# A change to a kernel

A Trainium2 kernel in raw Bass. Each change is traced through the code before it is run; then its result is given, and at the end why.

## The inputs

From the reference program:

~~~python
D_MODEL = 1024
BATCH = 1
SEQ = 256
DEPTH = 2
N_MIXERS = 2
N_POOL_LAYERS = (DEPTH + 1) // 2
N_ATTN_LAYERS = DEPTH // 2
ALPHA = (2.0 * DEPTH) ** 0.25
BETA = (8.0 * DEPTH) ** -0.25
LN_EPS = 1e-5
POOL_WINDOWS = (2, 4, 8, 16)
N_GROUPS = len(POOL_WINDOWS)
GROUP_W = D_MODEL // N_GROUPS
HEAD_DIM = 64
N_HEADS = D_MODEL // (2 * HEAD_DIM)
V_DIM = 2 * HEAD_DIM
D_ATTN = N_HEADS * V_DIM
Q_BLOCK = 128
NUM_BUCKETS = 32
MAX_EXACT = NUM_BUCKETS // 2
MAX_DISTANCE = 128
D_FF = ((int(math.ceil(8 * D_MODEL / 3)) + 255) // 256) * 256
DEPTH_2 = 1
N_HEADS_A = 8
N_HEADS_B = 8
D_A = N_HEADS_A * HEAD_DIM
D_B = N_HEADS_B * HEAD_DIM
N_IDX_HEADS = 8
IDX_DIM = 64
D_RNN = 512
N_RNN_BLOCKS = 8
RNN_BLOCK = D_RNN // N_RNN_BLOCKS
CONV_WIDTH = 4
LRU_C = 8.0
D_FF_2 = 4 * D_MODEL
MOBA_BLOCK = 256
MOBA_TOPK = 3
DSA_MAX_TOPK = 256
N_BUCKETS = 32
N_BRANCHES = 3
N_ATTN_HEADS = N_HEADS_A + N_HEADS_B
EPS = 1e-6
NEG = -1e30
D_IN = sum(IN_SPLITS)
_drawn_inputs = setup_inputs
def setup_inputs(seed=0):
    out = dict(first_inputs(seed))
    for name, value in second_inputs(seed + 1).items():
        if name != "x":
            out[name + "_2"] = value
    return out
def setup_inputs(seed=0):
    import zlib
    import numpy as np
    out = dict(_drawn_inputs(seed))
    spreads = {}
    factors = {'pool_scale': 4.373, 'subln_g': 5.042, 'b_r_2': 8.0, 'b_i_2': 6.576}
    for name, (base, spread) in spreads.items():
        noise = np.random.default_rng([zlib.crc32(name.encode()), seed]).standard_normal(out[name].shape)
        drawn = base * np.exp(spread * noise) if base else spread * noise
        out[name] = __import__('jax').numpy.asarray(drawn.astype(out[name].dtype))
    for name, factor in factors.items():
        out[name] = (out[name] * factor).astype(out[name].dtype)
    return out
~~~

## The kernel

This version passes the check below. Parts that the changes do not touch are left out, as marked.

~~~python
import math
from contextlib import ExitStack
import numpy as np
import concourse.bass as bass
from concourse import mybir
F32 = mybir.dt.float32
F32R = mybir.dt.float32r
ALU = mybir.AluOpType
ACT = mybir.ActivationFunctionType
P = 128
SEQ = 256
NT = SEQ // P
D = 1024
# ... lines 14 to 16 left out
DEPTH = 2
ALPHA = (2.0 * DEPTH) ** 0.25
LN_EPS = 1e-5
EPS = 1e-6
WINDOWS = (2, 4, 8, 16)
NG = len(WINDOWS)
REACH = max(WINDOWS)
HEADS = 8
DH = 64
# ... lines 26 to 30 left out
CT = D_RNN // P
# ... lines 32 to 35 left out
SM = DH ** -0.5
# ... lines 37 to 65 left out
U_MLP = U_WO2 + 4
U_END = U_MLP + 2 * NCH2
# ... lines 68 to 85 left out
        started += step_of(unit) is not None
        turns.append((unit, apply, score))
    assert applied == scored == started == A_END
    return turns
TURNS = mixer_turns()
# ... lines 91 to 96 stand in the diff
    COPIED[_u] = len(COPIED)
CHUNKS = [(0, 0), (0, 1), (1, 0), (1, 1), (0, 2), (1, 2)]
ROWS = {}
_row = 0
for _name, _n in (("conv_b_2", 4), ("b_r_2", 4), ("b_i_2", 4), ("lru_lambda_2", 4), ("conv_w_2", 16),
                  ("subln_g", 1)):
    ROWS[_name] = (_row, _n)
    _row += _n
NROWS = _row
# ... lines 106 to 114 left out
def pool_matrices():
    m = np.zeros((P, NG, P + REACH + P), np.float32)
    for g, w in enumerate(WINDOWS):
        full = np.zeros((SEQ, SEQ), np.float32)
        for t in range(SEQ):
            full[max(0, t + 1 - w):t + 1, t] = np.float32(1.0) / np.float32(min(t + 1, w))
        full -= np.eye(SEQ, dtype=np.float32)
# ... lines 122 to 129 left out
def build(nc, t, out):
    with ExitStack() as ctx:
        def sb(name, shape, dt=F32):
            return ctx.enter_context(nc.sbuf_tensor(name, shape, dt))
        def sem(name):
            return ctx.enter_context(nc.semaphore(name))
# ... lines 136 to 138 left out
        x = sb("x_rows", [P, NT, D])
        x_both = sb("x_both", [P, KT, 2 * SEQ], F32R)
        x_hi, x_lo = x_both[:, :, 0:SEQ], x_both[:, :, SEQ:2 * SEQ]
        table = sb("table", [P, 16, SEQ])
        gb = sb("gb", [P, 3, D])
        ident = sb("ident", [P, P])
        causal = sb("causal", [P, SEQ])
        par = sb("par", [P, NROWS])
# ... lines 147 to 150 left out
        e_lam = sb("e_lam", [P, 2])
        sub_gain = sb("sub_gain", [P, 1])
        wi_t = sb("wi_t", [KI_COLS, SEQ])[DH:KI_COLS, :]
        wi_s = sb("wi_s", [P, NT, IDX_HEADS])
        stats = sb("stats", [P, NT, 2, 6])
        mv = sb("mv", [P, NT, 2])
        vareps = sb("vareps", [P, 16])
        rstd = sb("rstd", [P, 16])
# ... lines 159 to 164 left out
        arena = sb("arena", [P, 13728])
        arena_r = sb("arena_r", [P, 6144 + 160], F32R)[:, 160:]
        def view(at, *dims):
            n = int(np.prod(dims))
            v = arena[:, at:at + n]
# ... lines 170 to 172 left out
                v = v.rearrange("p (a b c) -> p a b c", a=dims[0], b=dims[1])
            return v
        ffn_e, ffn_t, ffn_h = view(0, 512), view(512, 512), view(1024, 512)
        gate_sum, up_sum = (view(1536 + 512 * i, 2, 256) for i in range(2))
        h_hi, h_lo = ([arena_r[:, at + 1024 * j:at + 1024 * j + 512].rearrange("p (a b) -> p a b", a=2)
# ... lines 178 to 184 stand in the diff
        nbuf = view(10240, NT, D)
        v1, o1 = view(0, NT, D), view(2048, NT, D)
        qk = [view(4096 + 512 * i, 2, SEQ) for i in range(2)]
        o_hi, o_lo = (arena_r[:, 2048 * i:2048 * i + 2048].rearrange("p (h t) -> p h t", h=HEADS) for i in range(2))
        logit, prob_e, prob, prob_t = view(5120, 2, 384), view(5888, 2, 384), view(6656, 2, 384), view(7424, 2, 384)
        v_a, v_b = view(0, NT, 512), view(1024, NT, 512)
        qi, ki, dots = view(2048, 4, SEQ), view(3072, SEQ), view(3328, 2, 384)
# ... lines 192 to 194 left out
        xc, conv, yc, wri = view(9344, CT, 260), view(10384, CT, SEQ), view(11408, CT, SEQ), view(12432, 2, CT, P)
        gr, gi, ra, rt = (view(4096 + 1024 * i, CT, SEQ) for i in range(4))
        rq, gl = view(12432, CT, SEQ), view(8192, CT, SEQ)
        head_scr, sq_scr = view(10240, NT, P), view(8192, NT, D)
        merged, sig, prod = view(0, KT, SEQ), view(2048, 4, SEQ), view(3072, 4, SEQ)
        banks8 = ctx.enter_context(nc.psum_tensor("bank", [P, 8, 512], F32))
        bank = [banks8[:, i, :] for i in range(8)]
# ... lines 202 to 218 left out
        x_in = [sem(f"x_in{i}") for i in range(NT)]
        small_in = sem("small_in")
        row_in = sem("row_in")
# ... lines 222 to 228 left out
        set_done = sem("set_done")
        wri_zero = sem("wri_zero")
        pe_start = sem("pe_start")
# ... lines 232 to 234 left out
        pool_copied = sem("pool_copied")
        pool_scaled = sem("pool_scaled")
        mixed = sem("mixed")
        rows_done = sem("rows_done")
# ... lines 239 to 241 left out
        rstd_ready = sem("rstd_ready")
        ss_ready = sem("ss_ready")
# ... lines 244 to 249 left out
        psum_open = sem("psum_open")
        seeded = sem("seeded")
        scale_in = sem("scale_in")
        scale_spread = sem("scale_spread")
        scale_copied = sem("scale_copied")
# ... lines 255 to 258 left out
        small_read = sem("small_read")
# ... lines 260 to 286 left out
        yc_rounded = sem("yc_rounded")
        y_ready = sem("y_ready")
        gate_act = sem("gate_act")
        p_read = sem("p_read")
# ... lines 291 to 296 stand in the diff
            return slice(h * 512, (h + 1) * 512)
        def col(name, k=0):
            at = ROWS[name][0] + k
            return par[:, at:at + 1]
        SMALL = 16 * 4
        def cols(name, k):
            at = ROWS[name][0] + k
            return par[:, at:at + 4]
# ... lines 305 to 308 left out
        def load(eng, unit, slot, parts, waits=True):
# ... lines 310 to 319 left out
        def load_heads(eng, unit, w, q0, k0):
            dst = part(raw, unit % SLOTS, KT)
            load(eng, unit, unit % SLOTS, [(dst[:, :, h * P:(h + 1) * P], by_rows(w, 0, KT, c, P))
                                           for h, c in enumerate((q0, k0))])
        def load_ffn(eng, f, between=None):
# ... lines 325 to 345 left out
        def load_mlp(eng):
# ... lines 347 to 358 left out
            load_unit(eng, U_END - 1, by_rows(down, DFF2 // P - 2, 2, 0, D))
        @block.sync
        def _(eng):
            eng.dma_start(pool_m, t["c_pool"]).then_inc(pool_m_in, 16)
            for i in range(NT):
                eng.dma_start(x[:, i, :], t["x"][i * P:(i + 1) * P, :]).then_inc(x_in[i], 16)
# ... lines 365 to 367 left out
            def load_ln0():
                for r, name in enumerate(("ln_mix_g", "ln_mix_b")):
                    src = t[name].rearrange("a b -> (a b)")[0:D]
                    eng.dma_start(gb[:, r, :], src.partition_broadcast(P)).then_inc(ln0_in, 16)
# ... lines 372 to 398 left out
                for j in range(2):
                    load_unit(eng, U_GATE + 3 * c + j, by_rows(w, 0, KT, O_GT + b * D + of_half * 512 + j * 256, 256))
                load_unit(eng, U_GATE + 3 * c + 2,
                          by_rows(t[("w_pa_2", "w_pb_2", "w_pc_2")[b]], 0, 4, of_half * 512, 512))
# ... lines 403 to 412 stand in the diff
            return nc.tensor.matmul(*a, skip_group_check=True, **k)
        def three(out_, w, w_rest, a, a_rest, start, stop):
            mm(out_, w, a, start=start, stop=False)
            mm(out_, w, a_rest, start=False, stop=False)
            return mm(out_, w_rest, a, start=False, stop=stop)
        def project(slot, outs, hi, lo, nk=KT):
            whi, wlo = (part(w, slot, nk) for w in (w_hi, w_lo))
            for j, o in enumerate(outs):
# ... lines 421 to 424 left out
        def apart(banks, w, cols, ks, first):
            for j, b in enumerate(banks):
                for k in ks:
                    last = mm(b[:, 0:cols], w[:, k, j * P:(j + 1) * P], x_both[:, k, 0:cols],
                              start=(first and k == 0), stop=(not first and k == KT - 1))
            return last
        def project_apart(slot, banks, narrow_first=False, between=None):
            turns = [(part(w_hi, slot, KT), 2 * SEQ), (part(w_lo, slot, KT), SEQ)]
            if narrow_first:
                turns.reverse()
            for n, (w, cols) in enumerate(turns):
# ... lines 436 to 439 left out
        def first_apart(eng, unit, rounds, banks):
            whi, wlo = (part(w, unit % SLOTS, KT) for w in (w_hi, w_lo))
            eng.wait_ge(hi_done, 2 * unit + 2)
            for h in range(2):
                eng.wait_ge(x_ready, 4 * rounds + 2 * h + 2)
                apart(banks, whi, 2 * SEQ, range(4 * h, 4 * h + 4), True)
            eng.wait_ge(lo_done, unit + 1)
            return apart(banks, wlo, SEQ, range(KT), False)
        def first_project(eng, unit, rounds):
            whi, wlo = (part(w, unit % SLOTS, KT) for w in (w_hi, w_lo))
            eng.wait_ge(lo_done, unit + 1)
            for h in range(2):
                eng.wait_ge(x_ready, 4 * rounds + h + 3)
                for j, o in enumerate(two4):
# ... lines 454 to 458 left out
        def row_phase(eng, unit, rounds, begin):
            for j in range(begin, 2):
# ... lines 461 to 463 left out
                rows((unit + j) % SLOTS, acc, x_hi, x_lo, 2 * j, 2, D, False, False).then_inc(unit_done, 1)
# ... lines 465 to 483 left out
        def last_pair(eng, unit, first, second, ready=None, between=None):
# ... lines 485 to 502 left out
        def quarter_done(eng, phase, units, i, h):
            if (i, h) == (NT - 1, 1):
                eng.wait_ge(unit_done, units)
            else:
                eng.wait_ge(rows_done, 3 * phase + 2 * i + h + 1)
        acc = [[bank[0][:, :], bank[1][:, :]], [bank[2][:, :], bank[3][:, :]]]
# ... lines 509 to 541 left out
        def pe_ffn(eng, f, rounds):
# ... lines 543 to 554 left out
            def down(i, unit, slot):
                eng.wait_ge(lo_done, unit + 1)
                eng.wait_ge(h_ready, i + (f * NCH + 1))
                rows(slot, acc, h_hi[0], h_lo[0], 0, 2, D, False, False).then_inc(unit_done, 1)
# ... lines 559 to 563 left out
            eng.wait_ge(seeded, 8 + 8 * f)
# ... lines 565 to 575 left out
        def pe_mlp(eng):
# ... lines 577 to 586 left out
            def down(i, unit, slot):
                eng.wait_ge(lo_done, unit + 1)
                eng.wait_ge(m_ready, i + 1)
                rows(slot, acc, h_hi[0], h_lo[0], 0, 2, D, False, False).then_inc(unit_done, 1)
# ... lines 591 to 605 left out
            eng.wait_ge(lo_done, U_END - 1)
# ... lines 607 to 664 left out
        def pe_mixer(eng):
            score_unit = {step_of(u): u for u in range(U_QI, U_GATE)}
            for unit, apply, score_step in TURNS:
# ... lines 668 to 690 left out
                if U_VA <= unit < U_MOBA:
                    if unit == U_VA:
                        eng.wait_ge(proj_copied, COPIED[U_KI] + 1)
                        for i in range(NT):
                            last = nc.tensor.transpose(bank[5][:, IDX_HEADS * i:IDX_HEADS * (i + 1)],
                                                       wi_t[:, i * P:(i + 1) * P], ident[DH:KI_COLS, DH:KI_COLS])
# ... lines 697 to 703 left out
        def pe_gates(eng):
# ... lines 705 to 707 left out
            for m in range(2):
                for c in range(CT):
                    last = mm(bank[2 * m + c // 2][:, (c % 2) * 256:(c % 2) * 256 + 256], wri[:, m, c, :],
# ... lines 711 to 728 left out
                    eng.wait_ge(y_ready, 1)
                b = CHUNKS[c][1]
                project(unit % SLOTS, [bank[6 + j // 2][:, (j % 2) * 256:(j % 2) * 256 + 256] for j in range(4)],
                        y_hi[:, b], y_lo[:, b], nk=4).then_inc(unit_done, 1)
# ... lines 733 to 750 stand in the diff
                for k in range(KT):
                    b, o, g = bank[4 + k // 2], (k % 2) * 256, k // 2
                    last = mm(b[:, o + dst:o + dst + src.stop - src.start], x[:, i, k * P:(k + 1) * P],
# ... lines 754 to 770 stand in the diff
                        eng.wait_ge(pool_copied, g + 1)
                        if g % 2 == 0:
                            eng.wait_ge(pool_scaled, g // 2 + 1)
                    if g % 2 == 0:
                        eng.wait_ge(seeded, 2 * i + g // 2 + 1)
                    for k in range(2):
                        last = mm(acc[i][g // 2][:, (g % 2) * 256:(g % 2) * 256 + 256],
# ... lines 778 to 781 left out
            eng.wait_ge(small_read, 3)
# ... lines 783 to 788 left out
            rows(U_V % SLOTS, acc, x_hi, x_lo, 0, 2, D, True, False, (0,),
                 lambda: pe_norm(eng, V_NORM, x, ((1, 0), (1, 1))))
            eng.wait_ge(x_ready, 4 * V_NORM + 2)
            rows(U_V % SLOTS, acc, x_hi, x_lo, 0, 2, D, True, False, (1,)).then_inc(unit_done, 1)
            for j in range(1, 4):
# ... lines 794 to 796 left out
                rows((U_V + j) % SLOTS, acc, x_hi, x_lo, 2 * j, 2, D, False, j == 3).then_inc(unit_done, 1)
            def open_tile(i):
                eng.wait_ge(logits_read, HEADS - 1 + i)
                for h in range(2):
                    last = mm(acc[i][h], o_hi[:, 0, 0:P], arena_r[:, 0:512], start=True, stop=True)
                last.then_inc(psum_open, 1)
# ... lines 803 to 820 left out
            def wo_rows(j, i, between=None):
                return rows((U_WO + j) % SLOTS, acc, o_hi, o_lo, 2 * j, 2, D, False, False, (i,), between, 0)
            eng.wait_ge(lo_done, U_WO + 1)
            eng.wait_ge(seeded, 10)
# ... lines 825 to 831 left out
            eng.wait_ge(seeded, 12)
# ... lines 833 to 844 left out
            eng.wait_ge(seeded, 20)
# ... lines 846 to 852 left out
        def round_unit(eng, unit, slot, landed, fresh=False, indexer=False):
# ... lines 854 to 861 left out
            for h in range(2):
                c = slice(h * UW // 2, (h + 1) * UW // 2)
                nc.scalar.activation(w_hi[slot][:, c], raw[slot][:, c], ACT.Copy).then_inc(hi_done, 1)
        def rest_unit(eng, unit, slot, indexer=False):
# ... lines 866 to 882 left out
        def s_pair(eng, p):
            eng.wait_ge(n_turned, 4 * O_NORM + p + 1)
            nc.scalar.activation(o_hi[:, 2 * p:2 * p + 2, :], bank[7][:, :].rearrange("p (h t) -> p h t", h=2),
                                 ACT.Identity, scale=sub_gain[:, 0:1]).then_inc(x_rounded, 1)
        def s_seed_tile(eng, i, factor):
            for h in range(2):
                nc.scalar.activation(acc[i][h], x[:, i, half(h)], ACT.Copy, scale=factor).then_inc(seeded, 1)
        def s_round(eng, ev, i, h):
            count, b = quarter(ev, i, h)
            eng.wait_ge(n_turned, count)
            nc.scalar.activation(x_hi[:, 4 * h:4 * h + 4, i * P:(i + 1) * P],
                                 b[:, :].rearrange("p (k t) -> p k t", k=4), ACT.Copy).then_inc(x_rounded, 1)
        def s_rounds(eng, ev, tiles=range(NT)):
# ... lines 896 to 898 left out
        def s_seed(eng, n, factor):
            for i in range(NT):
                for h in range(2):
                    eng.wait_ge(n_ready, n + 2 * i + h + 1)
                    nc.scalar.activation(acc[i][h], x[:, i, half(h)], ACT.Copy, scale=factor).then_inc(seeded, 1)
        hidden_rows = ffn_h.rearrange("p (a b) -> p a b", a=2)
        def s_ffn(eng, f):
            u0 = U_FFN[f]
            def tanh_of(i):
                eng.wait_ge(gate_read, i + (f * NCH + 1))
                nc.scalar.activation(ffn_e.rearrange("p (a b) -> p a b", a=2), gate_sum, ACT.Tanh,
                                     scale=0.5).then_inc(tanh_done, 1)
            def round_h(i, before, buf=0):
# ... lines 912 to 914 left out
                nc.scalar.activation(h_hi[buf], hidden_rows, ACT.Copy).then_inc(h_rounded, 1)
# ... lines 916 to 934 left out
        def s_mlp(eng):
            def round_h(i, before, buf=0):
# ... lines 937 to 939 left out
                nc.scalar.activation(h_hi[buf], hidden_rows, ACT.Copy).then_inc(m_rounded, 1)
# ... lines 941 to 982 left out
        def s_copy_unit(eng, unit):
            eng.wait_ge(unit_done, unit + 1)
            both = bank[5 if unit in BANK5 else 4][:, :].rearrange("p (a b) -> p a b", a=2)
            if unit == U_KI:
                nc.scalar.activation(wi_t, bank[4][DH:KI_COLS, 0:SEQ], ACT.Copy)
                nc.scalar.activation(ki[0:DH, :], bank[4][0:DH, 0:SEQ], ACT.Copy)
                nc.scalar.activation(ki[DH:P, :], bank[4][0:DH, 0:SEQ], ACT.Copy).then_inc(proj_copied, 1)
# ... lines 990 to 998 left out
            nc.scalar.activation(dst, both, ACT.Copy).then_inc(proj_copied, 1)
# ... lines 1000 to 1033 left out
        def s_merged(eng, h):
            eng.wait_ge(merged_ready, h + 1)
            nc.scalar.activation(x_hi[:, 4 * h:4 * h + 4, :], merged[:, 4 * h:4 * h + 4, :],
                                 ACT.Identity, scale=0.5).then_inc(merged_rounded, 1)
        def s_gates(eng):
            for c in range(6):
                for j in range(3):
                    s_split(eng, U_GATE + 3 * c + j + 2)
                    if (c, j) == (0, 0):
                        eng.wait_ge(ri_ready, 1)
                        for m, o, f, k in ((0, gr, ACT.Exp, -1.0), (1, gi, ACT.Tanh, 0.5)):
                            for n in range(CT):
                                src = bank[2 * m + n // 2][:, (n % 2) * 256:(n % 2) * 256 + 256]
                                last = nc.scalar.activation(o[:, n, :], src, f, scale=k,
# ... lines 1048 to 1050 left out
                        for i in range(NT):
                            for h in range(2):
                                nc.scalar.activation(acc[i][h], x[:, i, half(h)], ACT.Copy).then_inc(seeded, 1)
                        eng.wait_ge(proj_copied, len(COPIED))
                        nc.scalar.activation(gl, yc, ACT.Square).then_inc(gelu_sq, 1)
                    if (c, j) == (1, 2):
                        eng.wait_ge(ri_sig, CT)
                        for n in range(CT):
                            nc.scalar.activation(rt[:, n, :], gr[:, n, :], ACT.Tanh, scale=lru_c[:, n:n + 1])
                            nc.scalar.activation(ra[:, n, :], gr[:, n, :], ACT.Exp, scale=lru_c[:, n:n + 1])
                            last = nc.scalar.activation(rq[:, n, :], gr[:, n, :], ACT.Exp,
                                                        scale=lru_c[:, CT + n:CT + n + 1])
                        last.then_inc(lru_act, 1)
                        eng.wait_ge(gelu_z, 1)
                        nc.scalar.activation(gl, gl, ACT.Tanh, scale=GELU_B).then_inc(gelu_t, 1)
                    if (c, j) == (2, 2):
                        eng.wait_ge(lru_u2, 1)
                        nc.scalar.activation(rt, rt, ACT.Sqrt, scale=-0.25).then_inc(lru_root, 1)
                    if (c, j) == (4, 0):
                        eng.wait_ge(yc_ready, 1)
                        nc.scalar.activation(y_hi[:, 2], yc, ACT.Copy).then_inc(yc_rounded, 1)
# ... lines 1072 to 1074 left out
                    if j < 2:
# ... lines 1076 to 1078 left out
                        nc.scalar.activation(sig[:, 2 * j:2 * j + 2, :],
                                             bank[4 + j][:, :].rearrange("p (a b) -> p a b", a=2),
                                             ACT.Tanh, scale=0.5).then_inc(gate_act, 1)
            s_merged(eng, 1)
        def s_rms(eng, n, tiles=range(NT)):
            for i in tiles:
                for h in range(2):
                    if n == 0:
                        eng.wait_ge(z_ready, 2 * i + h + 1)
                        src = x[:, i, half(h)]
                    else:
                        quarter_done(eng, 2 + n, U_MLP if n == 1 else U_END, i, h)
                        src = acc[i][h]
                    nc.scalar.activation(sq_scr[:, i, half(h)], src, ACT.Square,
# ... lines 1093 to 1123 stand in the diff
            s_ffn(eng, 0)
            eng.wait_ge(unit_done, U_V - 2)
            s_round(eng, V_NORM, 0, 0)
            s_split(eng, U_V + 1)
            s_round(eng, V_NORM, 0, 1)
            s_rounds(eng, V_NORM, (1,))
            eng.wait_ge(v_start, 1)
            nc.scalar.activation(sp[:, 2, :], sp[:, 1, :], ACT.Exp, scale=-1.0).then_inc(s_link, 1)
# ... lines 1132 to 1137 left out
            for i in range(NT):
                for h in range(2):
                    last = nc.scalar.activation(v1[:, i, h * 512:(h + 1) * 512], acc[i][h], ACT.Copy)
# ... lines 1141 to 1151 left out
            eng.wait_ge(psum_open, 2)
            s_seed_tile(eng, 0, ALPHA)
            s_softmax(eng, HEADS - 1)
            eng.wait_ge(psum_open, 3)
            s_seed_tile(eng, 1, ALPHA)
# ... lines 1157 to 1167 left out
            def scaled(i):
                eng.wait_ge(rstd_ready, 13 + i)
                for h in range(2):
                    eng.wait_ge(zg_ready, 2 * i + h + 1)
                    nc.scalar.activation(nbuf[:, i, half(h)], nbuf[:, i, half(h)], ACT.Identity,
                                         scale=rstd[:, i:i + 1]).then_inc(n_ready, 1)
# ... lines 1174 to 1183 left out
                s_split(eng, U_WO2 + j + 2)
            s_rms(eng, 1, (0,))
            s_split(eng, U_MLP + 1)
            s_rms(eng, 1, (1,))
            eng.wait_ge(unit_done, U_MLP)
# ... lines 1189 to 1194 stand in the diff
            def __call__(self, ins):
                self.n += 1
                ins.then_inc(self.s, 1)
                self.eng.wait_ge(self.s, self.n)
        V = nc.vector
        TILE_COLS = (slice(0, P), slice(P, 384))
        TABLE_COLS = (slice(P, SEQ), slice(0, SEQ))
        BACKWARDS = (slice(P - 1, None, -1), slice(SEQ - 1, None, -1))
        var_count = [0]
        def variance(out_cols, src, factor, eps):
            V.tensor_scalar(vareps[:, out_cols], src, factor, eps, ALU.mult, ALU.add).then_inc(var_ready, 1)
# ... lines 1206 to 1213 left out
        def v_pair_low(eng, p):
            eng.wait_ge(x_rounded, 4 * O_NORM + p + 1)
            h = slice(2 * p, 2 * p + 2)
            V.scalar_tensor_tensor(o_lo[:, h, :], bank[7][:, :].rearrange("p (h t) -> p h t", h=2), sub_gain[:, 0:1],
                                   o_hi[:, h, :].bitcast(F32), ALU.mult, ALU.subtract).then_inc(x_ready, 1)
        def v_statistics(eng, link, i, done):
            for h in range(2):
                done(i, h)
                ins = V.bn_stats(stats[:, i, h, :], acc[i][h])
# ... lines 1223 to 1225 left out
        def v_rows(eng, link, i, n, ready):
            for h in range(2):
                last = V.scalar_tensor_tensor(x[:, i, half(h)], acc[i][h], mv[:, i, 0:1], gb[:, 0, half(h)],
                                              ALU.subtract, ALU.mult)
            link(last)
            eng.wait_ge(rstd_ready, n)
            for h in range(2):
                V.scalar_tensor_tensor(x[:, i, half(h)], x[:, i, half(h)], rstd[:, i:i + 1], gb[:, 1, half(h)],
                                       ALU.mult, ALU.add).then_inc(ready, 1)
# ... lines 1235 to 1250 left out
        def v_merged_low(eng, h):
            eng.wait_ge(merged_rounded, h + 1)
            k = slice(4 * h, 4 * h + 4)
            V.scalar_tensor_tensor(x_lo[:, k, :], merged[:, k, :], 0.5, x_hi[:, k, :].bitcast(F32),
                                   ALU.mult, ALU.subtract).then_inc(x_ready, 2)
        def rms_variance(eng, link, n_rms, i):
            eng.wait_ge(ss_ready, 4 * n_rms + 2 * i + 2)
            link(V.tensor_tensor(sumsq[:, i, 2:3], sumsq[:, i, 0:1], sumsq[:, i, 1:2], ALU.add))
            return variance(slice(i, i + 1), sumsq[:, i, 2:3], 1.0 / D, EPS)
        def v_rms_rows(eng, i, n, row, in_psum):
            eng.wait_ge(rstd_ready, n)
            for h in range(2):
                src = acc[i][h] if in_psum else x[:, i, half(h)]
                V.scalar_tensor_tensor(nbuf[:, i, half(h)], src, rstd[:, i:i + 1], gb[:, row, half(h)],
                                       ALU.mult, ALU.mult).then_inc(n_ready, 1)
# ... lines 1266 to 1268 left out
        def v_ffn(eng, f):
# ... lines 1270 to 1273 left out
            def silu(i):
                eng.wait_ge(tanh_done, i + (f * NCH + 1))
                V.scalar_tensor_tensor(ffn_t, ffn_e, 1.0, gate_sum.rearrange("p a b -> p (a b)"), ALU.add,
                                       ALU.mult).then_inc(silu_done, 1)
# ... lines 1278 to 1318 left out
        def v_mlp(eng):
            def square(i, unit, fresh=False, final=False, b=4):
# ... lines 1321 to 1330 left out
                V.scalar_tensor_tensor(ffn_h, total, 0.0, other, ALU.max, ALU.mult).then_inc(sq_done, 1)
# ... lines 1332 to 1357 left out
        def v_logits(eng, link, a):
# ... lines 1359 to 1365 left out
            for m in range(2):
                slot = a if a < A_MOBA else 8 + 2 * (a - A_MOBA) + m if a < A_DSA else 2 * (a - A_DSA) + m
                for i in range(NT):
                    c = TILE_COLS[i]
                    src = logit[:, m, c] if a >= A_DSA else bank[2 * (a % 2) + m][:, c]
                    last = V.tensor_tensor_reduce(logit[:, m, c], src, table[:, slot, BACKWARDS[i]], -SM, 3e38,
                                                  ALU.add, ALU.min, nmax[:, m, i:i + 1])
            last.then_inc(logits_read, 1)
        def v_probs(eng, link, a):
# ... lines 1375 to 1378 left out
            if a < A_MOBA:
                link(V.tensor_scalar(rz[:, 1, :], rz[:, 1, :], neg_lam[:, 0:1], None, ALU.mult))
            for m in range(1 if a < A_MOBA else 2):
                for i, c in enumerate(TILE_COLS):
                    last = V.tensor_scalar(prob[:, m, c], prob_e[:, m, c], rz[:, m, i:i + 1], None, ALU.mult)
            if a < A_MOBA:
                link(last)
                for i, c in enumerate(TILE_COLS):
                    last = V.scalar_tensor_tensor(prob[:, 0, c], prob_e[:, 1, c], rz[:, 1, i:i + 1], prob[:, 0, c],
                                                  ALU.mult, ALU.add)
            last.then_inc(prob_ready, 1)
        def v_out_step(eng, a):
            if a < A_MOBA:
                eng.wait_ge(applied, a + 1)
                V.tensor_copy(o1[:, :, a * VD:(a + 1) * VD],
                              bank[5][:, 0:SEQ].rearrange("p (a b) -> p a b", a=2)).then_inc(o_copied, 1)
            else:
                b, pr = (a - A_MOBA) // 4, (a - A_MOBA) % 4
                eng.wait_ge(o_squared, a + 1)
                V.tensor_tensor(y_lo[:, b, pr, :], bank[5][:, 0:SEQ], y_hi[:, b, pr, :].bitcast(F32),
                                ALU.subtract).then_inc(o_copied, 1)
        def v_dots(eng, link, g):
            for m in range(2):
                eng.wait_ge(dots_relu, 2 * g + m + 1)
                for i, c in enumerate(TILE_COLS):
                    w = wi_s[:, i, 2 * g + m:2 * g + m + 1]
                    if g == 0 and m == 0:
                        last = V.tensor_scalar(score[:, c], dots[:, m, c], w, None, ALU.mult)
                    else:
                        last = V.scalar_tensor_tensor(score[:, c], dots[:, m, c], w, score[:, c], ALU.mult, ALU.add)
                last.then_inc(dots_used, 1)
                eng.wait_ge(dots_used, 2 * g + m + 1)
            if g == 3:
                eng.wait_ge(causal_in, 16)
                for i, c in enumerate(TILE_COLS):
                    last = V.scalar_tensor_tensor(work[:, c], score[:, c], IDX_SCALE, causal[:, TABLE_COLS[i]],
                                                  ALU.mult, ALU.add)
                link(last)
        def v_topk_round(eng, link):
            for i, c in enumerate(TILE_COLS):
                last = V.max(top8[:, i, :], work[:, c])
            link(last)
            for i, c in enumerate(TILE_COLS):
                last = V.match_replace(work[:, c], top8[:, i, :], work[:, c], TAKEN)
# ... lines 1423 to 1429 stand in the diff
                ins = V.scalar_tensor_tensor(o, xc[:, n, tap:tap + 256], col("conv_w_2", 4 * tap + n), o,
                                             ALU.mult, ALU.add)
                if tap:
                    link(ins)
            ins.then_inc(conv_ready, 1)
        def v_mixer(eng, link):
            for unit, apply, score_step in TURNS:
# ... lines 1437 to 1447 left out
                if unit == U_MOBA - 2 + TOPK // 8:
                    link(V.tensor_scalar(chosen, work, -2e38, NEG, ALU.is_gt, ALU.mult))
# ... lines 1450 to 1453 left out
        def v_gates(eng, link):
            for c in range(6):
                half, b = CHUNKS[c]
                for j in range(3):
# ... lines 1458 to 1463 left out
                    if (c, j) == (1, 1):
                        eng.wait_ge(gelu_sq, 1)
                        link(V.tensor_scalar(gl, gl, GELU_A, 1.0, ALU.mult, ALU.add))
                        V.tensor_tensor(gl, gl, yc, ALU.mult).then_inc(gelu_z, 1)
                    if (c, j) == (1, 2):
                        eng.wait_ge(ri_act, 2)
                        link(V.scalar_tensor_tensor(gi, gi, 1.0, conv, ALU.add, ALU.mult))
                    if (c, j) == (2, 0):
                        eng.wait_ge(lru_act, 1)
                        link(V.scalar_tensor_tensor(rt, rq, 1.0, rt, ALU.add, ALU.mult))
                        V.tensor_scalar(rt, rt, -4.0 * ROOT_MIN, None, ALU.min).then_inc(lru_u2, 1)
                    if (c, j) == (2, 1):
                        eng.wait_ge(gelu_t, 1)
                        link(V.scalar_tensor_tensor(yc, gl, 1.0, yc, ALU.add, ALU.mult))
                    if (c, j) == (3, 0):
                        eng.wait_ge(lru_root, 1)
                        link(V.tensor_tensor(rt, rt, gi, ALU.mult))
                        for n in range(CT):
                            last = V.tensor_tensor_scan(gr[:, n, :], ra[:, n, :], rt[:, n, :], 0.0, ALU.mult, ALU.add)
                        link(last)
                    if (c, j) == (3, 1):
                        V.scalar_tensor_tensor(yc, yc, 0.5, gr, ALU.mult, ALU.mult).then_inc(yc_ready, 1)
# ... lines 1486 to 1508 left out
        def _(eng):
            link = Link(eng, v_link)
            for h in range(2):
                eng.wait_ge(scale_spread, h + 1)
                V.tensor_copy(gb[:, 2, half(h)], bank[h][:, :]).then_inc(scale_copied, 1)
            eng.wait_ge(scale_copied, 2)
            for h in range(2):
                eng.wait_ge(pool_w_in[h], 16)
                w = pool_w[:, 2 * h:2 * h + 2]
                scale = gb[:, 2, half(h)].rearrange("p (g d) -> p g d", g=2).unsqueeze(2).broadcast_to([P, 2, 2, 256])
                V.tensor_tensor(w, w, scale, ALU.mult).then_inc(pool_scaled, 1)
            v_layernorm(eng, link, 0, lambda i, h: eng.wait_ge(mixed, 2 * i + h + 1), ln0_in, 32, 1)
            v_ffn(eng, 0)
            eng.wait_ge(small_read, 1)
# ... lines 1523 to 1528 left out
            V.tensor_scalar(sub_gain[:, :], col("subln_g"), 1.0 - LAMBDA_INIT, None, ALU.mult).then_inc(v_start, 1)
# ... lines 1530 to 1533 left out
            eng.wait_ge(small_read, 3)
# ... lines 1535 to 1546 left out
            def v_pair_variance(p):
                eng.wait_ge(o_squared, 2 * p + 2)
                g = slice(2 * p, 2 * p + 2)
                V.tensor_scalar(by_head[0][:, :, g], sumsq[:, :, g], 1.0 / VD, LN_EPS,
                                ALU.mult, ALU.add).then_inc(var_ready, 1)
                var_count[0] += 1
                return var_count[0]
            def v_pair_rows(p, n):
                eng.wait_ge(rstd_ready, n)
# ... lines 1556 to 1558 left out
                V.tensor_tensor(o, o, r, ALU.mult).then_inc(n_ready, 1)
# ... lines 1560 to 1591 left out
            v_layernorm(eng, link, 3, lambda i, h: quarter_done(eng, 1, U_FFN[1], i, h), gb_in, 16 * 5,
                        U_FFN[1] + 1)
            v_ffn(eng, 1)
            ffn_done = lambda i, h: quarter_done(eng, 2, U_QI, i, h)
            def with_gain(i, h):
                V.tensor_tensor(nbuf[:, i, half(h)], x[:, i, half(h)], gb[:, 2, half(h)], ALU.mult)\
# ... lines 1598 to 1626 left out
            v_low(eng, 5, 0, 0)
            v_rms_rows(eng, 1, n_rms, 1, True)
            v_low(eng, 5, 1, 0)
            v_low(eng, 5, 0, 1)
            v_low(eng, 5, 1, 1)
# ... lines 1632 to 1640 stand in the diff
            G = nc.gpsimd
            def load_gb(*names_layers):
                for name, k, r in names_layers:
                    src = t[name].rearrange("a b -> (a b)")[k * D:(k + 1) * D]
                    eng.dma_start(gb[:, r, :], src.partition_broadcast(P)).then_inc(gb_in, 16)
            done = [0, 0]
            def ln_root():
                at = slice(done[1], done[1] + 1)
                eng.wait_ge(var_ready, done[0] + 1)
                G.tensor_tensor(rstd[:, at], vareps[:, at], minus_half[:, :], ALU.pow).then_inc(rstd_ready, 1)
                done[0] += 1
            def ln_roots():
                for i in range(NT):
# ... lines 1654 to 1669 stand in the diff
            eng.wait_ge(pool_scaled, 2)
            load_gb(("ln_ffn_g", 0, 0), ("ln_ffn_b", 0, 1), ("norm_mix_g_2", 0, 2))
            eng.wait_ge(small_read, 2)
            eng.dma_start(vec_dram, vec).then_inc(vec_out, 16)
            eng.wait_ge(vec_out, 16)
            def toeplitz(slot, head, n=2):
                src = bass.AP(vec_dram.tensor, vec_dram.offset + head * 384, [[1, P], [384, n], [1, SEQ]])
# ... lines 1677 to 1680 left out
            eng.wait_ge(pe_start, 3)
            G.memset(wri, 0.0).then_inc(wri_zero, 1)
            eng.wait_ge(wri_zero, 1)
            for m, name in enumerate(("w_r_2", "w_i_2")):
# ... lines 1685 to 1690 left out
            for p in range(4):
                v, r = (a[:, 0:2 * HEADS].rearrange("p (i h) -> p i h", i=NT)[:, :, 2 * p:2 * p + 2]
                        for a in (vareps, rstd))
                eng.wait_ge(var_ready, done[0] + 1)
                G.tensor_tensor(r, v, minus_half[:, 0:1].unsqueeze(2).broadcast_to([P, NT, 2]), ALU.pow)\
                    .then_inc(rstd_ready, 1)
# ... lines 1697 to 1709 left out
            G.memset(xc[:, :, 0:3], 0.0).then_inc(set_done, 1)
            ln_roots()
            ln_roots()
def kernel(**inputs):
# ... lines 1714 to 1716 left out
    arrays = {k: np.ascontiguousarray(v) for k, v in inputs.items()}
    arrays.update(constants())
    t = {k: nc.dram_tensor(k, v.shape, mybir.dt.from_np(v.dtype), kind="ExternalInput").ap()
         for k, v in arrays.items()}
# ... lines 1721 to 1737 left out
~~~

## The check

Each version is built for the chip and then run in the instruction-level simulator with its race detector on. The run must end, and the outputs must be finite and agree with the reference within bounds. A version can fail by a data race, a semaphore race, a deadlock, NaN or inf, wrong values, a read of memory that it has not written, or a refusal by the build. The simulator fills memory that was never written with NaN and refuses most reads of bytes that still belong to an earlier tile.

## Change 1, to the kernel above

~~~diff
--- before.py
+++ after.py
@@ -91,6 +91,7 @@
 HEAD_TURNS = [(U_HEAD + i if i < 8 else None, i - 2 if i >= 2 else None, i - 1 if 1 <= i <= 8 else None)
               for i in range(10)]
 V_NORM, O_NORM = 1, 2
+LAST_ROOT = 2 + 2 + 4 + 2 + 4 + 2 + 2
 KI_COLS = DH + IDX_HEADS
 COPIED = {}
 for _u in (*range(U_HEAD, U_HEAD + 8), *range(U_QI, U_KI + 1), *range(U_MOBA, U_GATE)):
@@ -178,7 +179,7 @@
                        for j in range(2)] for at in (0, 512))
         pool_m, pool_w, pool_d = view(0, NG, 2 * P + REACH), view(2048, NG, 2, 256), view(4096, KT, SEQ)
         onehot, vec, tab = arena[0:33, 12288:12672], arena[0:24, 13056:13440], arena[0:33, 13440:13464]
-        warm, scale_row = arena[:, 8192:8320], arena[0:1, 6144:7168]
+        warm, scale_rows = arena[:, 8192:8320], arena[:, 6144:7168]
         opener = arena_r[:, 0:512]
         lp, lprod, ones = arena[0:64, 13464:13468], arena[0:64, 13468:13470], arena[0:64, 13472:13600]
         prow = arena[0:NROWS, 13600:13728]
@@ -291,6 +292,8 @@
         merged_ready = sem("merged_ready")
         merged_rounded = sem("merged_rounded")
         out_ready = sem("out_ready")
+        out_gained = sem("out_gained")
+        out_scaled = sem("out_scaled")
         stored = sem("stored")
         block = ctx.enter_context(nc.Block())
         def half(h):
@@ -403,10 +406,9 @@
             for j in range(4):
                 load_unit(eng, U_WO2 + j, by_rows(t["w_o_2"], 2 * j, 2, 0, D))
             load_mlp(eng)
-            for i in range(NT):
-                for h in range(2):
-                    eng.wait_ge(out_ready, 2 * i + h + 1)
-                    eng.dma_start(out[i * P:(i + 1) * P, half(h)], x[:, i, half(h)]).then_inc(stored, 16)
+            for n, (i, h) in enumerate(((0, 0), (0, 1), (1, 1))):
+                eng.wait_ge(out_ready, n + 1)
+                eng.dma_start(out[i * P:(i + 1) * P, half(h)], x[:, i, half(h)]).then_inc(stored, 16)
             eng.wait_ge(stored, 2 * 16 * NT)
             eng.wait_ge(vec_out, 16)
         def mm(*a, **k):
@@ -733,18 +735,13 @@
         @block.tensor
         def _(eng):
             eng.wait_ge(set_done, 1)
-            for _ in range(16):
+            for _ in range(12):
                 mm(bank[6][:, 0:P], warm, warm, start=True, stop=True)
-            eng.wait_ge(set_done, 3)
-            for n in (2, 3):
-                last = mm(bank[n][:, :], opener[:, 0:P], opener, start=True, stop=True)
-            last.then_inc(psum_open, 1)
             eng.wait_ge(scale_in, 16)
             for h in range(2):
-                mm(bank[h][:, :], ones[0:1, :], scale_row[:, half(h)], start=True, stop=True)\
+                mm(bank[h][:, :], warm, scale_rows[:, half(h)], start=True, stop=True)\
                     .then_inc(scale_spread, 1)
-            for _ in range(2):
-                mm(bank[6][:, 0:P], warm, warm, start=True, stop=True)
+            mm(bank[6][:, 0:P], warm, warm, start=True, stop=True)
             eng.wait_ge(pool_m_in, 16)
             for i, (src, dst) in enumerate(((slice(0, P + REACH), 0), (slice(P + REACH, 2 * P + REACH), P))):
                 eng.wait_ge(x_in[i], 16)
@@ -754,17 +751,18 @@
                               pool_m[:, g, src], start=(i == 0 and k % 2 == 0), stop=(i == 1))
                     if i and k % 2:
                         last.then_inc(pooled, 1)
+            eng.wait_ge(set_done, 4)
+            for n in (2, 3):
+                last = mm(bank[n][:, :], opener[:, 0:P], opener, start=True, stop=True)
+            last.then_inc(psum_open, 1)
             eng.wait_ge(pool_copied, 1)
-            for _ in range(2):
-                mm(bank[4][:, 0:P], warm, warm, start=True, stop=True)
-            eng.wait_ge(pool_copied, NG)
             eng.wait_ge(small_in, SMALL)
             eng.wait_ge(row_in, 16 * len(ROWS))
-            nc.tensor.transpose(bank[7][:, 0:NROWS], prow, ident[0:NROWS, 0:NROWS]).then_inc(pe_start, 1)
-            eng.wait_ge(set_done, 5)
-            mm(bank[7][0:24, 64:448], tab, onehot, start=True, stop=True).then_inc(pe_start, 1)
+            nc.tensor.transpose(bank[4][:, 0:NROWS], prow, ident[0:NROWS, 0:NROWS]).then_inc(pe_start, 1)
+            eng.wait_ge(set_done, 6)
+            mm(bank[4][0:24, 64:448], tab, onehot, start=True, stop=True).then_inc(pe_start, 1)
             eng.wait_ge(lam_prod, 1)
-            mm(bank[7][:, 448:450], ones, lprod, start=True, stop=True).then_inc(pe_start, 1)
+            mm(bank[4][:, 448:450], ones, lprod, start=True, stop=True).then_inc(pe_start, 1)
             for i in range(NT):
                 for g in range(NG):
                     if i == 0:
@@ -1093,31 +1091,36 @@
                                          accum_out=sumsq[:, i, h:h + 1]).then_inc(ss_ready, 1)
         @block.scalar
         def _(eng):
-            eng.dma_start(scale_row, t["pool_scale"]).then_inc(scale_in, 16)
             eng.dma_start(ident[:, :], t["c_ident"]).then_inc(small_in, 16)
             with nc.allow_non_contiguous_dma("256 numbers"):
                 eng.dma_start(lp, t["lam_p"].rearrange("a b -> b a")).then_inc(lam_in, 16)
+            eng.wait_ge(set_done, 2)
+            eng.dma_start(scale_rows[0:1, :], t["pool_scale"]).then_inc(scale_in, 16)
             for dst, src in ((onehot, t["c_onehot"]), (tab[0:32, 0:8], t["rel_table"]),
                              (tab[0:32, 8:24], t["rel_bias_2"])):
                 eng.dma_start(dst, src).then_inc(small_in, 16)
-            eng.wait_ge(set_done, 4)
+            for name, (row, n) in ROWS.items():
+                eng.dma_start(prow[row:row + n, :], t[name]).then_inc(row_in, 16)
+            eng.wait_ge(set_done, 5)
             nc.scalar.activation(nmax[:, 0, 0:1], minus_half[:, :], ACT.Copy)
-            for i in range(NT):
-                eng.wait_ge(x_in[i], 16)
-                if i == 1:
-                    eng.wait_ge(psum_open, 1)
+            eng.wait_ge(x_in[0], 16)
+            for h in range(2):
+                eng.wait_ge(scale_copied, h + 1)
+                nc.scalar.activation(acc[0][h], x[:, 0, half(h)], ACT.Copy, scale=ALPHA).then_inc(seeded, 1)
+            def seed_tile1():
+                eng.wait_ge(x_in[1], 16)
+                eng.wait_ge(psum_open, 1)
                 for h in range(2):
-                    if i == 0:
-                        eng.wait_ge(scale_copied, h + 1)
-                    nc.scalar.activation(acc[i][h], x[:, i, half(h)], ACT.Copy, scale=ALPHA).then_inc(seeded, 1)
+                    nc.scalar.activation(acc[1][h], x[:, 1, half(h)], ACT.Copy, scale=ALPHA).then_inc(seeded, 1)
             for g in range(NG):
                 eng.wait_ge(pooled, g + 1)
                 nc.scalar.activation(pool_d[:, 2 * g:2 * g + 2, :], bank[4 + g][:, :].rearrange("p (a b) -> p a b", a=2),
                                      ACT.Copy).then_inc(pool_copied, 1)
+            seed_tile1()
             eng.wait_ge(pe_start, 3)
-            nc.scalar.activation(par[:, :], bank[7][:, 0:NROWS], ACT.Copy).then_inc(small_read, 1)
-            nc.scalar.activation(vec, bank[7][0:24, 64:448], ACT.Copy, scale=1.0 / SM).then_inc(small_read, 1)
-            nc.scalar.activation(e_lam[:, :], bank[7][:, 448:450], ACT.Exp).then_inc(small_read, 1)
+            nc.scalar.activation(par[:, :], bank[4][:, 0:NROWS], ACT.Copy).then_inc(small_read, 1)
+            nc.scalar.activation(vec, bank[4][0:24, 64:448], ACT.Copy, scale=1.0 / SM).then_inc(small_read, 1)
+            nc.scalar.activation(e_lam[:, :], bank[4][:, 448:450], ACT.Exp).then_inc(small_read, 1)
             s_split(eng, 0)
             s_rounds(eng, 0)
             s_split(eng, 1)
@@ -1189,6 +1192,12 @@
             s_rounds(eng, 5)
             s_mlp(eng)
             s_rms(eng, 2)
+            eng.wait_ge(out_gained, 1)
+            eng.wait_ge(rstd_ready, LAST_ROOT)
+            nc.scalar.activation(x[:, 1, 0:512], nbuf[:, 1, 0:512], ACT.Identity,
+                                 scale=rstd[:, 1:2]).then_inc(out_scaled, 1)
+            eng.wait_ge(out_scaled, 1)
+            eng.dma_start(out[P:SEQ, half(0)], x[:, 1, 0:512]).then_inc(stored, 16)
         class Link:
             def __init__(self, eng, s):
                 self.eng, self.s, self.n = eng, s, 0
@@ -1423,7 +1432,7 @@
             link(last)
         def v_conv(eng, link, n):
             eng.wait_ge(proj_copied, COPIED[U_XC + 1] + 1)
-            eng.wait_ge(set_done, 6)
+            eng.wait_ge(set_done, 7)
             o = conv[:, n, :]
             link(V.tensor_scalar(o, xc[:, n, 3:259], col("conv_w_2", 12 + n), col("conv_b_2", n), ALU.mult, ALU.add))
             for tap in (2, 1, 0):
@@ -1632,9 +1641,13 @@
             v_split(eng, U_MLP + 1)
             v_mlp(eng)
             for i in range(NT):
+                if i == NT - 1:
+                    eng.wait_ge(ss_ready, 4 * 2 + 2 * i + 1)
+                    V.tensor_tensor(nbuf[:, i, 0:512], acc[i][0], gb[:, 0, 0:512], ALU.mult).then_inc(out_gained, 1)
                 eng.wait_ge(rstd_ready, rms_variance(eng, link, 2, i))
-                for h in range(2):
-                    V.scalar_tensor_tensor(x[:, i, half(h)], acc[i][h], rstd[:, i:i + 1], gb[:, 0, half(h)],
+                for h in range(2 if i < NT - 1 else 1):
+                    at = h if i < NT - 1 else 1
+                    V.scalar_tensor_tensor(x[:, i, half(at)], acc[i][at], rstd[:, i:i + 1], gb[:, 0, half(at)],
                                            ALU.mult, ALU.mult).then_inc(out_ready, 1)
         @block.gpsimd
         def _(eng):
@@ -1654,16 +1667,15 @@
                     done[1] = i
                     ln_root()
             G.memset(warm, 1.0).then_inc(set_done, 1)
+            G.memset(scale_rows, 0.0).then_inc(set_done, 1)
             G.memset(ones, 1.0).then_inc(set_done, 1)
             G.memset(opener.bitcast(F32), 1.0).then_inc(set_done, 1)
             G.memset(minus_half[:, :], -0.5).then_inc(set_done, 1)
-            eng.wait_ge(set_done, 4)
+            eng.wait_ge(set_done, 5)
             G.memset(tab[32:33, :], 1.0).then_inc(set_done, 1)
-            for name, (row, n) in ROWS.items():
-                eng.dma_start(prow[row:row + n, :], t[name]).then_inc(row_in, 16)
             eng.dma_start(causal[:, :], t["c_causal"]).then_inc(causal_in, 16)
             eng.wait_ge(lam_in, 16)
-            eng.wait_ge(set_done, 5)
+            eng.wait_ge(set_done, 6)
             G.tensor_tensor(lprod, lp[:, 0:4:2], lp[:, 1:4:2], ALU.mult).then_inc(lam_prod, 1)
             ln_roots()
             eng.wait_ge(n_ready, 4)
~~~

### Trace

1. Inventory, in diff order.
- `LAST_ROOT` = 2+2+4+2+4+2+2 = 18.
- `scale_row` (one partition) becomes `scale_rows` = `arena[:, 6144:7168]`.
- New semaphores: `out_gained`, `out_scaled`.
- Sync stores three output quarters instead of four.
- PE prologue: 12 warm matmuls, `set_done` 3 gone, scale spread with `warm`, opener for banks 2 and 3 after pooling, small products in bank 4 instead of 7, `pool_copied` NG gone.
- Scalar prologue: `pool_scale` DMA behind `set_done` 2, row DMAs added, tile 1 seeded after the pool copies, small reads from bank 4.
- Scalar tail: scales `nbuf[:, 1, 0:512]` into `x[:, 1, 0:512]` and stores it.
- Vector: `set_done` 7 in `v_conv`; early gain into `nbuf`; one final quarter fewer.
- Pool: one more memset, row DMAs removed, `set_done` waits shifted.

2. Does every `set_done` wait match its producer? Pool's order is now warm 1, `scale_rows` 2, `ones` 3, opener 4, `minus_half` 5, `tab[32:33]` 6, `xc` 7. PE waits 1 for `warm`, 4 for the opener, 6 for `tab`, and `ones` (3) is covered by 6. Scalar waits 2 before the row DMA and 5 before `minus_half`. Pool waits 5, then 6. `v_conv` waits 7 for `xc`. Each number names the right memset.

3. Who fills `scale_rows` before PE reads all 128 partitions? The memset writes all of it, scalar's `eng.wait_ge(set_done, 2)` precedes the DMA into row 0, and PE waits `scale_in` 16, which that DMA raises. The order is therefore memset, DMA, matmul. The product of an all-ones `warm` with one live row and 127 zero rows is the scale in every partition, as the old K=1 product gave. `warm` is guarded by `set_done` 1. Output is 512 fp32, one bank.

4. Does the wider memset hit another tenant of the arena? The printed prologue views are `pool_m` 0–1088, `pool_w` 2048–4096, `pool_d` 4096–6144, `warm` 8192–8320, and small tensors from 12288. 6144–7168 on all partitions is free at that time; `prob_e`, `prob` and `gr` come far later, behind chains that include `scale_spread` and `pool_scaled`.

5. Can the prologue deadlock? Scalar's first seeds wait `scale_copied` 1 and 2; vector needs `scale_spread`; PE needs only `set_done` 1 and `scale_in`, whose DMA scalar issued earlier. Scalar then waits `pooled` 1..4. PE pools after `pool_m_in` and `x_in`, not waiting on scalar. PE then opens banks 2 and 3, and `seed_tile1` passes on `psum_open` 1. PE's `pool_copied` 1 is raised before that. `small_in` reaches 64 from ident, onehot and two tab DMAs; `row_in` reaches 96 from six DMAs, now issued by scalar before any wait on PE. `lam_prod` needs `lam_in` and `set_done` 6 only. `pe_start` 3 releases scalar. No cycle remains.

6. Are the seeds still safe under the written-bits? The Trainium skill's PSUM page says scalar writes leave the bits alone and a matmul without the starting flag adds only where they are set. Banks 0 and 1 get their bits from the scale matmuls, banks 2 and 3 from the opener; both cover 512 columns and all four quadrants (`opener[:, 0:P]` gives M=128). Seeds follow: counts 1, 2 for tile 0 and 3, 4 for tile 1, matching `2 * i + g // 2 + 1`. Good.

7. Does bank 4 collide? Pooling g=0 fills bank 4; scalar copies it and raises `pool_copied` 1; PE waits 1, then writes columns 0–33, 64–448 and 448–450. Scalar meanwhile reads banks 5, 6, 7, so the banks differ. The three products do not accumulate, so clearing bits among them is harmless. Scalar reads bank 4 only after `pe_start` 3. The next PE write to bank 4 must follow those reads: the printed `eng.wait_ge(small_read, 3)` stands a few lines after the mixing loop. Lines 778 to 781 between are left out; the open call and the raise of `mixed` have to fit there. The mixing itself writes `acc`, banks 0–3.

8. What replaces `pool_copied` NG? Each mixing pass with i=0 keeps `eng.wait_ge(pool_copied, g + 1)` before reading `pool_d`, so g=3 waits 4. That closes it.

9. Is 18 the right last root? `scaled` uses `13 + i` for the first RMS, so 12 roots precede. RMS 0 gives 13, 14; RMS 1 gives 15, 16; RMS 2 gives 17, 18. The tile-1 root lands in `rstd[:, 1:2]`, and Pool's last two `ln_roots()` calls supply 15–18. The constant agrees.

10. Tail on vector, i=0: `out_ready` 1, 2 as before. i=1: wait `ss_ready` 8+2+1 = 11, then `acc[1][0]` (bank 2) times gain into `nbuf`. Scalar's squares raise 9, 10 for tile 0 and 11 for bank 2, so scalar has left bank 2 and its own `quarter_done` put PE before it. Scalar may then square bank 3, another bank. Vector next waits 12 inside `rms_variance`, and reads bank 3 only after `rstd_ready`. No collision. `gb[:, 0]` was already read in i=0 on the same queue.

11. Are `nbuf` and `x` free? `nbuf[:, 1, 0:512]` is arena 11264–11776; `sq_scr` ends at 10240 and the printed MLP views lie below 2560. Its last earlier readers are PE transposes, followed by `n_turned`, `x_rounded` and vector's `v_low` steps before `v_mlp`. Scalar's new write to `x[:, 1, 0:512]` follows `out_gained`, which vector raises after all its earlier reads of `x`; vector writes the other half only.

12. Scalar tail: `out_gained` 1 and `rstd_ready` 18 need `ss_ready` 12, already raised by its `s_rms(eng, 2)`. SBUF operands and a `[P, 1]` scale are legal on this engine. `out_scaled` is awaited before the DMA. Sync stores (0,0), (0,1), (1,1) at `out_ready` 1, 2, 3; vector's third is `at = 1`, agreeing. With scalar's store, `stored` totals 4 × 16 = 64 = `2 * 16 * NT`, one wait on the full total, so several issuers do no harm. Regions of `out` are disjoint.

13. Values: the tail multiplies acc by gain then rstd, a reordering of one product; rounding differs trivially.

14. Weighing: no fault followed from any step. The riskiest access is the reuse of bank 4 for the small products, closed by `pool_copied` 1 before and `small_read` 3 after, with four unseen lines between. The forecast is that the version passes.

Verdict before the run: it passes the check (chance of passing: 86 in 100).

### Result

The version passed the check. It also gave the right result on a Trainium2 chip.

## Why change 1 passed

A near version failed with a data race:

~~~text
PsumBankConflict: PSUM bank conflict (core 0): Activation READ(bank) and the earlier DVE READ(bank) both use PSUM bank 2, partitions 0-31, and nothing orders them: the earlier instruction is DVE instruction #949 and engine Activation is only synchronized with DVE instructions through #944.
Prior Instruction I-7338 : DVE TensorTensor wait:S[rows_done]>=15 out=[dt.float32@arena_set+11264:[[13728, 128], [1, 512]]] in=[dt.float32@bank_set+1024:[[4096, 128], [1, 512]], dt.float32@gb_set:[[3072, 128], [1, 512]]] op=AluOpType.mult  update:S[out_gained]++1
[cut]
~~~

From that version to this one:

~~~diff
--- before.py
+++ after.py
@@ -1643,5 +1643,5 @@
             for i in range(NT):
                 if i == NT - 1:
-                    quarter_done(eng, 4, U_END, i, 0)
+                    eng.wait_ge(ss_ready, 4 * 2 + 2 * i + 1)
                     V.tensor_tensor(nbuf[:, i, 0:512], acc[i][0], gb[:, 0, 0:512], ALU.mult).then_inc(out_gained, 1)
                 eng.wait_ge(rstd_ready, rms_variance(eng, link, 2, i))
~~~

The place most easily broken is the early gain product, where vector reads `acc[1][0]`, bank 2, for tile 1 while scalar's `s_rms(eng, 2)` squares the same bank. The PSUM page says two engines on one bank and quadrant collide, reads against reads included.

The line that keeps them apart is `eng.wait_ge(ss_ready, 4 * 2 + 2 * i + 1)`. With i = 1 it is 11, and scalar's square of (1, 0) carries the eleventh `then_inc(ss_ready, 1)`, so vector reads bank 2 only after that square has completed.

The near version had `quarter_done(eng, 4, U_END, i, 0)` there: `rows_done` at 3·4 + 2·1 + 0 + 1 = 15, the value in the message. Scalar's square waits by `quarter_done(eng, 2 + n, ...)` with n = 2, the same phase 4 and count 15. Both engines were thus released by PE alone, and nothing ordered them with each other. The message names vector's instruction as the `TensorTensor` with `update:S[out_gained]++1`; the scalar partner is cut off, and is likely the square of (1, 0). Its report is bank 2, partitions 0-31.

Waiting on `ss_ready` still covers PE, since scalar's square waited for the quarter itself.

The trace in hindsight. Step 10 decided it: it computed 11, tied it to scalar's square of bank 2, and saw that PE is covered through scalar's own `quarter_done`. Step 7 is sound for the printed lines, but rested on the left-out lines 778 to 781; step 11 relied on left-out lines for `n_turned`. The pass settles those orders for the simulator, and the chip run gave the right result. Step 14 called bank 4 "the riskiest access", whereas the near failure lay in bank 2, which step 10 had closed. Recounted: `LAST_ROOT` 18, `stored` 64, `set_done` 7, `row_in` 96 (6 × 16). Step 4 slips in one name: `gr` is arena 4096–5120, and the later view on 6144–7168 is `ra`; its conclusion stands, since `ra` also comes far later.

To carry over. When a new instruction reads a PSUM bank and quadrant that another engine also reads, check that one of the two waits on the other's completion, not only on the matmul that filled the bank.
